# A change to a kernel

A Trainium2 kernel in Tile for eight cores. Each change is traced through the code before it is run; then its result is given, and at the end why.

## The inputs

From the reference program:

~~~python
D_MODEL = 1024
BATCH = 1
SEQ = 1024
DEPTH = 1
CTX_LEN = 256
GRID_W = 64
N_HEADS = 16
N_KV_HEADS = 4
GROUP = N_HEADS // N_KV_HEADS
HEAD_DIM = D_MODEL // N_HEADS
ATTN_WIDTH = N_HEADS * HEAD_DIM
KV_WIDTH = N_KV_HEADS * HEAD_DIM
WINDOW = 128
Q_BLOCK = 128
ROPE_BASE = 10000.0
CONV_WIDTH = D_MODEL
CONV_SIZE = 3
N_EXPERTS = 16
EXPERT_FF = D_MODEL
CAPACITY_FACTOR = 2
N_MOD = 6
IN_WIDTH = ATTN_WIDTH + 2 * KV_WIDTH + 3 * CONV_WIDTH + 2 * D_MODEL
EPS = 1e-6
NEG_INF = -1e30
kernel_name = "hybrid_gated_swa_shortconv_ecmoe_dit"
_drawn_inputs = setup_float32
def setup_float32(seed: int = 0) -> dict:
    key = jax.random.key(0)
    ks = jax.random.split(key, 20)
    f32 = jnp.float32
    def nrm(k, shape, scale):
        return jax.random.normal(k, shape, f32) * scale
    return {
        'x': nrm(ks[0], (BATCH, SEQ, D_MODEL), 1.0),
        'c': nrm(ks[1], (BATCH, D_MODEL), 1.0),
        'ctx': nrm(ks[2], (BATCH, CTX_LEN, D_MODEL), 1.0),
        'c_ctx': nrm(ks[3], (D_MODEL,), 1.0),
        'w_mod': nrm(ks[4], (DEPTH, D_MODEL, N_MOD * D_MODEL), 0.5 * D_MODEL ** -0.5),
        'b_mod': nrm(ks[5], (DEPTH, N_MOD * D_MODEL), 0.02),
        'norm1_g': 1.0 + nrm(ks[6], (DEPTH, D_MODEL), 0.02),
        'w_in': nrm(ks[7], (DEPTH, D_MODEL, IN_WIDTH), D_MODEL ** -0.5),
        'attn_sink': nrm(ks[8], (DEPTH, N_KV_HEADS, GROUP), 0.5),
        'conv_w': nrm(ks[9], (DEPTH, CONV_SIZE, CONV_WIDTH), CONV_SIZE ** -0.5),
        'w_proj_attn': nrm(ks[10], (DEPTH, ATTN_WIDTH, D_MODEL), ATTN_WIDTH ** -0.5),
        'w_proj_conv': nrm(ks[11], (DEPTH, CONV_WIDTH, D_MODEL), CONV_WIDTH ** -0.5),
        'w_out': nrm(ks[12], (DEPTH, D_MODEL, D_MODEL), D_MODEL ** -0.5),
        'norm2_g': 1.0 + nrm(ks[13], (DEPTH, D_MODEL), 0.02),
        'w_router': nrm(ks[14], (DEPTH, D_MODEL, N_EXPERTS), D_MODEL ** -0.5),
        'w_exp_gate': nrm(ks[15], (DEPTH, N_EXPERTS, D_MODEL, EXPERT_FF), D_MODEL ** -0.5),
        'w_exp_up': nrm(ks[16], (DEPTH, N_EXPERTS, D_MODEL, EXPERT_FF), D_MODEL ** -0.5),
        'w_exp_down': nrm(ks[17], (DEPTH, N_EXPERTS, EXPERT_FF, D_MODEL), EXPERT_FF ** -0.5),
        'final_norm_g': 1.0 + nrm(ks[18], (D_MODEL,), 0.02),
    }
def setup_float32(seed=0):
    import zlib
    import numpy as np
    out = dict(_drawn_inputs(seed))
    spreads = {}
    factors = {'ctx': 15.206,
     'b_mod': 2.909,
     'norm1_g': 6.835,
     'attn_sink': 8.0,
     'norm2_g': 43.393,
     'final_norm_g': 8.52,
     'c_ctx': 4.507}
    for name, (base, spread) in spreads.items():
        noise = np.random.default_rng([zlib.crc32(name.encode()), seed]).standard_normal(out[name].shape)
        drawn = base * np.exp(spread * noise) if base else spread * noise
        out[name] = jnp.asarray(drawn.astype(out[name].dtype))
    for name, factor in factors.items():
        out[name] = (out[name] * factor).astype(out[name].dtype)
    return out
def setup_inputs():
    return {k: jnp.asarray(v).astype(jnp.bfloat16) for k, v in setup_float32(0).items()}
~~~

## The kernel

This version passes the check below. Parts that the changes do not touch are left out, as marked.

~~~python
from contextlib import ExitStack
import numpy as np
import ml_dtypes
import concourse.bass as bass
from concourse import mybir
from concourse.libnrt import PhysicalAddress, get_dma_mask_from_physical, logical_to_physical_core_id
bf = mybir.dt.bfloat16
hf = mybir.dt.float16
f32 = mybir.dt.float32
i32 = mybir.dt.int32
ACT = mybir.ActivationFunctionType
OP = mybir.AluOpType
GROUPS = [list(range(8))]
SP = mybir.EngineType.SP
def input_shard_spec():
    C = ("core_a", "core_b", "hbm")
    return {
        "attn_sink": (None, ("core_a", "core_b"), "hbm"),
        "conv_w": (None, None, C),
        "w_exp_gate": (None, C, None, None),
        "w_exp_up": (None, C, None, None),
        "w_exp_down": (None, C, None, None),
    }
def _constants():
    P = np.arange(128)
# ... lines 26 to 46 left out
    iota = np.tile(P.astype(np.float32), (128, 1))
# ... lines 48 to 54 left out
    inv = 10000.0 ** (-np.arange(16, dtype=np.float32) / 16)
    ar = row[:, None] * inv[None]
    ac = col[:, None] * inv[None]
    ang = np.concatenate([ar, ar, ac, ac], axis=1).T
    ang = np.concatenate([ang, ang], axis=0)
    cs = np.stack([np.cos(ang), np.sin(ang)], axis=1).astype(np.float16)
    code = (1023 - (np.arange(8)[None, :] * 128 + P[:, None])).astype(np.int32)
    return cb[:, 128:].copy(), ch, cs, ident, idb, np.repeat(code[:, :, None], 2, axis=2).copy()
def kernel(tc, ins, outs):
    nc = tc.nc
    V, S, G, T = nc.vector, nc.scalar, nc.gpsimd, nc.tensor
# ... lines 66 to 76 left out
    def after_dep(d, refs):
        for a in refs:
            tc.add_manual_dep(d.ins, a.ins.name, mybir.DependencyInfo(mybir.DependencyClass.Sync, mybir.DependencyReason.DATA), reason="pace")
        return d
    def paced(d, depth=3, after=()):
        ref = list(after)
        if len(last_pf) >= depth:
            ref.append(last_pf[-depth])
        after_dep(d, ref)
        last_pf.append(d)
        return d
    MS_MID = {mybir.EngineType.SP, mybir.EngineType.PE, mybir.EngineType.Activation, mybir.EngineType.DVE, mybir.EngineType.Pool}
    MS_ALL = {mybir.EngineType.SP, mybir.EngineType.PE, mybir.EngineType.Activation, mybir.EngineType.DVE, mybir.EngineType.Pool}
    NW1, NW2 = 40, 14
    MS_ATT = {mybir.EngineType.SP, mybir.EngineType.Pool}
    MS_BACK = {mybir.EngineType.SP, mybir.EngineType.PE, mybir.EngineType.Activation, mybir.EngineType.DVE, mybir.EngineType.Pool}
    with tc.sbuf_pool(name="sb", bufs=1) as pool:
# ... lines 94 to 98 left out
        def tl(shape, dt, name, **k):
            return pool.tile(shape, dt, name=name, **k)
        def ts(shape, dt, name, **k):
            return spool.tile(shape, dt, name=name, **k)
# ... lines 103 to 137 left out
        junk = tl([128, 1024], hf, "junk")
        mhalf = tl([128, 2], f32, "mhalf")
        G.memset(mhalf[:], -0.5)
        warm = tl([128, 2], f32, "warm")
        S.activation(out=warm[:], in_=mhalf[:], func=ACT.Tanh)
        def rstd_of(ss, n, w, name):
            ms = tl([n, w], f32, name + "_ms")
            V.tensor_scalar(out=ms[:], in0=ss, scalar1=1.0 / 1024, scalar2=1e-6, op0=OP.mult, op1=OP.add)
            r = tl([n, w], f32, name + "_r")
            G.tensor_tensor(out=r[:], in0=ms[:], in1=mhalf[0:n, 0:w], op=OP.pow)
            return r
        hx = tl([128, 8, 1280], hf, "hx", tag="big4")
# ... lines 150 to 158 left out
        def src_of(i):
            return xr[:, i, :] if i < 8 else cr[:, i - 8, :]
        def stat(i):
            sc_ = ssx[:, i:i + 1]
            if i not in (1, 3, 7):
                S.activation(out=junk[:], in_=src_of(i), func=ACT.Square, accum_out=sc_)
            else:
                jk = wk.tile([128, 1024], bf, name="jk", bufs=1)
                V.scalar_tensor_tensor(out=jk[:], in0=src_of(i), scalar=1.0, in1=src_of(i), op0=OP.mult, op1=OP.mult, accum_out=sc_)
        def rst(p):
            rpair[p] = rstd_of(ssx[:, 2 * p:2 * p + 2], 128, 2, f"rp{p}")
        pm_stack = ExitStack()
        pm = pm_stack.enter_context(tc.psum_pool(name="pm", bufs=2))
        def mm_block(nm, half):
            ps = pm.tile([128, 512], f32, name="mm")
            for k in range(8):
                T.matmul(ps[:], wblk[nm][:, k, :], hx[:, k, half * 512:(half + 1) * 512], start=k == 0, stop=k == 7)
            return ps
# ... lines 177 to 179 left out
        with tc.psum_pool(name="p0", bufs=1) as p0:
            dgs = {}
            def diag(p):
                dg = wk.tile([128, 2, 128], hf, name="dg", bufs=4)
                for j in range(2):
                    V.tensor_scalar(out=dg[:, j, :], in0=idb[:], scalar1=rpair[p][:, j:j + 1], scalar2=None, op0=OP.mult)
                    dgs[2 * p + j] = dg[:, j, :]
            def banks():
                return [p0.tile([128, 512], f32, name="hp", bufs=4) for _ in range(4)]
            def tmm(hp, ks, tiles, col):
                for n, k in enumerate(ks):
                    for i in tiles:
                        T.matmul(hp[n][:, col(n, i):col(n, i) + 128], src_of(i)[:, k * 128:(k + 1) * 128], dgs[i], start=True, stop=True)
            def ev(k, src, dst, w):
                if k % 2 == 0:
                    S.activation(out=dst, in_=src, func=ACT.Identity, scale=A1[:, w, k:k + 1], bias=B1[:, w, k:k + 1])
                else:
                    V.tensor_scalar(out=dst, in0=src, scalar1=A1[:, w, k:k + 1], scalar2=B1[:, w, k:k + 1], op0=OP.mult, op1=OP.add)
            def kv_half(h):
                ps = mm_block("kv", h)
                S.copy(out=kvT[:, h * 512:(h + 1) * 512], in_=ps[:])
            def q_half(h):
                ps = mm_block("q", h)
                S.copy(out=qT[:, h * 512:(h + 1) * 512], in_=ps[:])
            with tc.collective(replica_groups=GROUPS, shared_outs=[mod1[:]], sems=1) as cc:
                stat(0)
                cps = p0.tile([128, 16], bf, name="vps")
# ... lines 207 to 209 left out
                th = tl([128, 16], f32, "th")
                S.activation(out=th[:], in_=cv[:], func=ACT.Tanh, scale=0.5)
                stat(1)
                sl = tl([128, 16], f32, "sl")
                V.scalar_tensor_tensor(out=sl[:], in0=th[:], scalar=1.0, in1=cv[:], op0=OP.add, op1=OP.mult)
                V.tensor_scalar(out=scs[:], in0=sl[:].rearrange("p (w k) -> p k w", w=2), scalar1=0.5, scalar2=None, op0=OP.mult)
                rst(0)
                stat(2)
                stat(3)
                diag(0)
                mps = p0.tile([128, 4], f32, name="mps")
# ... lines 221 to 246 left out
            vps = p0.tile([128, 67], bf, name="vps")
# ... lines 248 to 256 left out
            for w in range(2):
                V.tensor_add(out=B1[:, w, :], in0=m1[:, 0:8, w], in1=bmod[:, 0:8])
                V.tensor_add(out=A1[:, w, :], in0=m1[:, 8:16, w], in1=bmod[:, 8:16])
                V.scalar_tensor_tensor(out=A1[:, w, :], in0=A1[:, w, :], scalar=1.0, in1=n1g, op0=OP.add, op1=OP.mult)
            tmm(hp, range(4), (2, 3), half)
            ev(0, hp[0][:], hx[:, 0, 0:512], 0)
# ... lines 263 to 304 left out
        def load_w(tile_, src):
            for k in range(8):
                paced(nc.sync.dma_start(out=tile_[:, k, :], in_=src[k * 128:(k + 1) * 128, :]))
# ... lines 308 to 344 left out
        nsinks = tl([128, 2], f32, "nsinks")
        V.tensor_scalar(out=nsinks[:], in0=sink[:], scalar1=-1.0, scalar2=None, op0=OP.mult)
        sink8 = tl([128, 2], bf, "sink8")
        V.tensor_scalar(out=sink8[:], in0=sink[:], scalar1=8.0, scalar2=None, op0=OP.mult)
        with tc.psum_pool(name="p1", bufs=2, reuse_waits="tile") as p1:
            def rope_k(h):
                sl_ = slice(h * 512, (h + 1) * 512)
                sp = p1.tile([128, 1024], f32, name="sc")
                T.matmul(sp[:, 0:512], dup, kvT[:, sl_], start=True, stop=True)
                T.matmul(sp[:, 512:1024], rk, kvT[:, sl_], start=True, stop=True)
                t1 = wk.tile([128, 512], hf, name="t1")
                t2 = wk.tile([128, 512], hf, name="t2")
                V.tensor_mul(out=t1[:], in0=sp[:, 0:512], in1=cs[:, 0, sl_])
                V.tensor_mul(out=t2[:], in0=sp[:, 512:1024], in1=cs[:, 1, sl_])
                V.tensor_add(out=kA[0:64, sl_], in0=t1[0:64, :], in1=t2[0:64, :])
                V.tensor_add(out=kB[64:128, sl_], in0=t1[64:128, :], in1=t2[64:128, :])
            def rope_q(h):
                sl_ = slice(h * 512, (h + 1) * 512)
                sp = p1.tile([128, 1024], f32, name="sc")
                T.matmul(sp[:, 0:512], rq, qT[:, sl_], start=True, stop=True)
                t1 = wk.tile([128, 512], hf, name="t1")
                t2 = wk.tile([128, 512], hf, name="t2")
                V.tensor_mul(out=t1[:], in0=qT[:, sl_], in1=cs[:, 0, sl_])
                V.tensor_mul(out=t2[:], in0=sp[:, 0:512], in1=cs[:, 1, sl_])
                V.tensor_add(out=qr[:, sl_], in0=t1[:], in1=t2[:])
            def scores(b, h):
# ... lines 371 to 373 left out
                sp = p1.tile([128, 1024], f32, name="sc")
# ... lines 375 to 380 left out
                sm = wk.tile([128, 641], f32, name="sm")
                nm = wk.tile([128, 1], f32, name="nm", bufs=3)
                V.tensor_tensor_reduce(out=sm[:, n0:n1], in0=sp[:, n0:n1], in1=mask[:, n0:n1], scale=-0.125, scalar=nsinks[:, h:h + 1],
                                       op0=OP.add, op1=OP.min, accum_out=nm[:])
                pp = wk.tile([128, 641], hf, name="pp", bufs=3)
                den = wk.tile([128, 1], f32, name="den", bufs=3)
                S.activation(out=pp[:, n0:n1], in_=sm[:, n0:n1], func=ACT.Exp, bias=nm[:], scale=-1.0, accum_out=den[:])
                return pp, den
            ons = {}
            def keys_of(b):
                return range(1 if b == 0 else 0, 4 if b == 7 else 5)
            def st_b(b, h, pp):
                js = keys_of(b)
                pt = p1.tile([128, 5, 128], hf, name="pt", bufs=1)
                for j in js:
                    T.transpose(pt[:, j, :], pp[:, j * 128 + (j == 4):(j + 1) * 128 + (j == 4)], ident)
                pT = wk.tile([128, 5, 128], hf, name="pT")
                S.copy(out=pT[:, js[0]:js[-1] + 1, :], in_=pt[:, js[0]:js[-1] + 1, :])
                return pT
            def st_c(b, h, pT, den):
                js = keys_of(b)
                if h == 0:
                    on_t = wk.tile([128, 128], hf, name="on")
                    po_t = p1.tile([128, 256], f32, name="po", bufs=1)
                    ons[b] = (on_t, po_t)
                on, opq = ons[b]
                vt = [b - 1, b, 8, 9, b + 1]
                for j in js:
                    T.matmul(opq[:, h * 64:(h + 1) * 64], pT[:, j, :], vn[:, vt[j], :], start=j == js[0], stop=j == js[-1])
                V.reciprocal(out=den[:], in_=den[:])
                V.tensor_scalar(out=on[:, h * 64:(h + 1) * 64], in0=opq[:, h * 64:(h + 1) * 64], scalar1=den[:], scalar2=1.0 / 64, op0=OP.mult, op1=OP.mult)
            def st_d(b):
                ot = ons[b][1][:, 128:192].bitcast(hf)
                T.transpose(ot, ons[b][0][:], ident)
                V.tensor_copy(out=oT[:, b * 128:(b + 1) * 128], in_=ot)
            def ctx_stats():
                stat(8)
                stat(9)
                rst(4)
                diag(4)
            def ctx_tr(n):
                ps = pm.tile([128, 512], f32, name="mm")
                for kk in range(2):
                    for i in (8, 9):
                        c0 = kk * 256 + (i - 8) * 128
                        T.matmul(ps[:, c0:c0 + 128], src_of(i)[:, (2 * n + kk) * 128:(2 * n + kk + 1) * 128], dgs[i], start=True, stop=True)
                for kk in range(2):
                    k = 2 * n + kk
                    S.activation(out=hx[:, k, 1024:1280], in_=ps[:, kk * 256:(kk + 1) * 256], func=ACT.Identity, scale=A1[:, 1, k:k + 1], bias=B1[:, 1, k:k + 1])
            def ctx_kv():
                ps = pm.tile([128, 512], f32, name="mm")
                for k in range(8):
                    T.matmul(ps[:, 0:256], wblk["kv"][:, k, :], hx[:, k, 1024:1280], start=k == 0, stop=k == 7)
                S.copy(out=kvT[:, 1024:1280], in_=ps[:, 0:256])
            def ctx_keys():
                pd = pm.tile([128, 512], f32, name="mm")
                T.matmul(pd[:, 0:256], dup, kvT[:, 1024:1280], start=True, stop=True)
                S.copy(out=kA[0:64, 1024:1280], in_=pd[0:64, 0:256])
                S.copy(out=kB[64:128, 1024:1280], in_=pd[64:128, 0:256])
            def values():
                for g in range(2):
                    vp = p1.tile([128, 5, 128], hf, name="pt", bufs=1)
                    for j in range(5):
                        T.transpose(vp[:, j, :], kvT[:, (g * 5 + j) * 128:(g * 5 + j + 1) * 128], ident)
                    V.tensor_copy(out=vn[:, g * 5:g * 5 + 5, :], in_=vp[:, :, 64:128])
            def f_c(h):
                ps = mm_block("c", h)
                return lambda: S.copy(out=cT[:, h * 512:(h + 1) * 512], in_=ps[:])
            def f_u(h):
                ps = mm_block("u", h)
                return lambda: V.tensor_mul(out=zT[:, 1 + h * 512:1 + (h + 1) * 512], in0=ps[:], in1=cT[:, h * 512:(h + 1) * 512])
            def f_conv(h, i):
                lo, hi = h * 512, (h + 1) * 512
                def run():
                    if i == 0:
                        V.tensor_scalar(out=cT[:, lo:hi], in0=zT[:, 1 + lo:1 + hi], scalar1=convw[:, 1:2], scalar2=None, op0=OP.mult)
                        V.scalar_tensor_tensor(out=cT[:, lo:hi], in0=zT[:, lo:hi], scalar=convw[:, 0:1], in1=cT[:, lo:hi], op0=OP.mult, op1=OP.add)
                    else:
                        V.scalar_tensor_tensor(out=cT[:, lo:hi], in0=zT[:, 2 + lo:2 + hi], scalar=convw[:, 2:3], in1=cT[:, lo:hi], op0=OP.mult, op1=OP.add)
                return run
            def f_b(h):
                ps = mm_block("b", h)
                return lambda: V.scalar_tensor_tensor(out=yT[:, h * 512:(h + 1) * 512], in0=ps[:], scalar=1.0 / 64, in1=cT[:, h * 512:(h + 1) * 512], op0=OP.mult, op1=OP.mult)
            def f_g(g, h):
                ps = mm_block(f"g{g}", h)
                def run():
                    tg = wk.tile([128, 512], f32, name="tg")
                    S.activation(out=tg[:], in_=ps[:], func=ACT.Tanh, scale=0.5)
                    V.tensor_scalar(out=gts[:, g, h * 512:(h + 1) * 512], in0=tg[:], scalar1=0.5, scalar2=0.5, op0=OP.mult, op1=OP.add)
                return run
            def f_m2():
                mps2 = pm.tile([128, 512], f32, name="mm")
                for i in range(4):
                    for k in range(8):
                        T.matmul(mps2[:, i:i + 1], wm2[:, k, i * 128:(i + 1) * 128], scs[:, k, 0:1], start=k == 0, stop=k == 7)
                return lambda: V.tensor_copy(out=msend2[:], in_=mps2[:, 0:4])
            def f_prep():
                V.tensor_add(out=mv[:], in0=m2[:].rearrange("p r i -> p (r i)"), in1=bmod[:, 16:48])
                V.scalar_tensor_tensor(out=A2[:], in0=mv[:, 16:24], scalar=1.0, in1=n2g, op0=OP.add, op1=OP.mult)
                V.tensor_copy(out=mvb[:], in_=mv[:])
                for k in range(8):
                    V.tensor_scalar(out=wr32[:, k, :], in0=wr[:, k, :], scalar1=A2[:, k:k + 1], scalar2=None, op0=OP.mult)
                V.tensor_copy(out=wr2[:, :, 0:16], in_=wr32[:])
                V.tensor_sub(out=wr2[:, :, 16:32], in0=wr32[:], in1=wr2[:, :, 0:16])
                V.tensor_copy(out=wrb[:], in_=wr[:])
            def f_bc(dst, off):
                gp = pm.tile([128, 512], f32, name="mm")
                gh = gp[:].bitcast(hf)
                for k in range(8):
                    T.transpose(gh[:, k * 128:(k + 1) * 128], mvb[:, off + k:off + k + 1].broadcast_to([128, 128]), ident)
                return lambda: S.copy(out=dst[:], in_=gh)
            def f_lgB():
                lb = pm.tile([128, 512], f32, name="mm")
                for k in range(8):
                    T.matmul(lb[:, 0:16], mvb[:, 8 + k:9 + k].broadcast_to([128, 128]), wrb[:, k, :], start=k == 0, stop=k == 7)
                return lambda: V.tensor_copy(out=lgB[:], in_=lb[:, 0:16])
            def f_xT():
                gp = pm.tile([128, 512], f32, name="mm")
                gh = gp[:].bitcast(bf)
                for k in range(8):
                    T.transpose(gh[:, k * 128:(k + 1) * 128], x_own[:, k * 128:(k + 1) * 128], idb[:])
                return lambda: S.activation(out=xTo[:], in_=gh.rearrange("p (k t) -> p k t", k=8), func=ACT.Copy, scale=1.0 / 64)
            sps = {}
            def f_s(h, ms_):
                if ms_[0] == 0:
                    sps[h] = pm.tile([128, 512], f32, name="mm")
                ps = sps[h]
                for m in ms_:
                    for f in range(8):
                        T.matmul(ps[:, m * 128:(m + 1) * 128], wpc[:, f, (h * 4 + m) * 128:(h * 4 + m + 1) * 128], r_y[:, f, :], start=f == 0, stop=f == 7)
            def f_s_ev(h):
                ps = sps[h]
                V.tensor_mul(out=mcs[h][:], in0=ps[:].rearrange("p (m t) -> p m t", m=4),
                             in1=r_g[:].rearrange("p r j t -> p (r j) t")[:, 8 + h * 4:12 + h * 4, :])
            with tc.collective(replica_groups=GROUPS, shared_outs=[m2[:], r_g[:], r_y[:], r_o[:]], sems=4) as cc:
                def send_m2():
                    i0 = cc.remote_dma_broadcast_einops(m2[:], msend2[:], remote_sem=cc.sems[0], repeat="R p f -> S p R f")
                    cc.wait_inc(cc.sems[0], i0, acquire=[m2[:]])
                def send_y():
                    i0 = cc.remote_dma_broadcast_einops(r_y[:], yT[:].rearrange("p (s t) -> p s t", s=8), remote_sem=cc.sems[1], rearrange="R p S t -> S p R t")
                    cc.wait_inc(cc.sems[1], i0, acquire=[r_y[:]])
                def send_g():
                    i1 = cc.remote_dma_broadcast_einops(r_g[:], gts[:].rearrange("p j (s t) -> p j s t", s=8), remote_sem=cc.sems[2], rearrange="R p j S t -> S p R j t")
                    cc.wait_inc(cc.sems[2], i1, acquire=[r_g[:]])
# ... lines 525 to 535 left out
                def later(*fs):
                    return lambda: (lambda: [f() for f in fs])
# ... lines 538 to 594 left out
        with tc.collective(replica_groups=GROUPS, shared_outs=[aff[:], xall[:], rko[:]], sems=5) as cc:
            with tc.psum_pool(name="p2", bufs=1, reuse_waits="tile") as p2:
                lg = p2.tile([128, 16], f32, name="lg")
                sqp = p2.tile([128, 16], f32, name="ssq")
                gat = r_g[:].rearrange("p r j t -> p (r j) t")
                for lo, hi in ((0, 4), (4, 6), (6, 8)):
                    aps = p2.tile([128, 4, 128], f32, name="aps", bufs=2)
# ... lines 602 to 604 left out
                    ma = wk.tile([128, 4, 128], hf, name="ma")
# ... lines 606 to 608 left out
                def oproj(e, ms_):
                    if ms_[0] == 0:
                        opt[e] = p2.tile([128, 128], f32, name="ops", bufs=3)
                    for m in ms_:
                        T.matmul(opt[e][:], wo[:, m, e * 128:(e + 1) * 128], mT[:, m, :], start=m == 0, stop=m == 7)
                for e in range(3):
                    oproj(e, range(0, 4))
                def logits(e):
                    for i in range(2):
                        T.matmul(lg[:], xs[:, e, :], wr2[:, e, 16 * i:16 * i + 16], start=e == 0 and i == 0, stop=e == 7 and i == 1)
                    T.matmul(sqp[:, 0:1], sq[:, e, :], ones[:], start=e == 0, stop=e == 7)
                xp = p2.tile([128, 1024], hf, name="tp")
                for e in range(8):
                    oproj(e, range(4, 8) if e < 3 else range(8))
                    V.scalar_tensor_tensor(out=xs[:, e, :], in0=opt[e][:], scalar=mv[:, e:e + 1], in1=xTo[:, e, :], op0=OP.mult, op1=OP.add)
                    if e < 7:
                        S.activation(out=sq[:, e, :], in_=xs[:, e, :], func=ACT.Square)
                    else:
                        V.tensor_mul(out=sq[:, e, :], in0=xs[:, e, :], in1=xs[:, e, :])
                    if e >= 4:
                        logits(e - 4)
                for e in range(4, 7):
                    logits(e)
                    for k in range(2 * e - 8, 2 * e - 6):
                        T.transpose(xp[:, k * 128:(k + 1) * 128], xs[:, k, :], ident)
                logits(7)
                msq = tl([128, 1], f32, "ms2")
                V.tensor_scalar(out=msq[:], in0=sqp[:, 0:1], scalar1=1.0 / 1024, scalar2=1e-6 / 4096, op0=OP.mult, op1=OP.add)
                r2 = tl([128, 1], f32, "r2")
                G.tensor_tensor(out=r2[:], in0=msq[:], in1=mhalf[:, 0:1], op=OP.pow)
                for k in range(6, 8):
                    xtr = T.transpose(xp[:, k * 128:(k + 1) * 128], xs[:, k, :], ident)
                def warm_pe(pool_tile, n, refs=()):
                    for i in range(n):
                        d = T.matmul(pool_tile[:, 0:128], idb[:], idb[:], start=True, stop=True)
                        if i == 0:
                            after_dep(d, refs)
                gt = p2.tile([128, 4, 128], f32, name="aps", bufs=2)
                gh = gt[:].rearrange("p a b -> p (a b)").bitcast(hf)
                for k in range(8):
                    g_ = T.transpose(gh[:, k * 128:(k + 1) * 128], mvb[:, 24 + k:25 + k].broadcast_to([128, 128]), ident)
                    after_dep(g_, [xtr])
                    xtr = g_
                warm_pe(p2.tile([128, 128], f32, name="ops", bufs=3), NW1, [xtr])
                S.activation(out=xn2[:, 0:128], in_=xp[:, 0:128], func=ACT.Copy, scale=r2[:])
                lgs = tl([128, 16], f32, "lgs")
                V.scalar_tensor_tensor(out=lgs[:], in0=lg[:], scalar=r2[:], in1=lgB[:], op0=OP.mult, op1=OP.add)
                lmx = tl([128, 1], f32, "lmx")
                V.reduce_max(out=lmx[:], in_=lgs[:], axis=mybir.AxisListType.X, negate=True)
                V.tensor_scalar(out=xn2[:, 128:512], in0=xp[:, 128:512], scalar1=r2[:], scalar2=None, op0=OP.mult)
                lsm = tl([128, 1], f32, "lsm")
                S.activation(out=affs[:], in_=lgs[:], func=ACT.Exp, bias=lmx[:], accum_out=lsm[:])
                lri = tl([128, 1], f32, "lri")
                V.reciprocal(out=lri[:], in_=lsm[:])
                V.tensor_scalar(out=affs[:], in0=affs[:], scalar1=lri[:], scalar2=1e-30, op0=OP.mult, op1=OP.max)
                S.activation(out=xn2[:, 512:1024], in_=xp[:, 512:1024], func=ACT.Copy, scale=r2[:])
                S.activation(out=xnew[:], in_=xp[:], func=ACT.Copy, scale=64.0)
                S.copy(out=g2bc[:], in_=gh)
            ms.close()
            ms.enter_context(tc.manual_schedule(engines=MS_BACK))
            def send_x(sem, lo, hi):
                inc = cc.remote_dma_broadcast_einops(xall[:, :, lo:hi], xn2[:, lo:hi], remote_sem=cc.sems[sem], repeat="R p d -> S p R d")
                cc.wait_inc(cc.sems[sem], inc, acquire=[xall[:, :, lo:hi]])
            send_x(4, 0, 128)
            i0 = cc.remote_dma_broadcast_einops(aff[:], affs[:].rearrange("p (s e) -> p s e", s=8), remote_sem=cc.sems[0], rearrange="R p S e -> S p R e")
            cc.wait_inc(cc.sems[0], i0, acquire=[aff[:]])
            send_x(1, 128, 512)
            send_x(3, 512, 1024)
            x_send = cc.last_trigger
            we["d", 1] = tl([128, 8, 1024], bf, "wd1", tag="big2")
            last_pf.extend([x_send] * 3)
            for k in range(5, 8):
                paced(nc.sync.dma_start(out=we["d", 0][:, k, :], in_=ins["w_exp_down"][0, 0][k * 128:(k + 1) * 128, :]))
            load_w(we["g", 1], ins["w_exp_gate"][0, 1])
            load_w(we["u", 1], ins["w_exp_up"][0, 1])
            load_w(we["d", 1], ins["w_exp_down"][0, 1])
            ppool = stage.enter_context(tc.psum_pool(name="p5", bufs=1, reuse_waits="tile"))
            def bank(tag):
                return ppool.tile([128, 512], f32, name="b" + tag, tag=tag)
            key = tl([128, 8, 2], f32, "key")
            nkey = tl([128, 8, 2], f32, "nkey")
            ki = key[:].bitcast(i32)
            V.scalar_tensor_tensor(out=ki, in0=aff[:].bitcast(i32), scalar=-1024, in1=code[:], op0=OP.bitwise_and, op1=OP.bitwise_or)
            V.tensor_scalar(out=nkey[:], in0=key[:], scalar1=-1.0, scalar2=None, op0=OP.mult)
            junk3 = ts([128, 8, 128], bf, "junk3", tag="sq")
            twos = tl([128, 1], f32, "twos")
            G.memset(twos[:], 2.0)
            rank1 = [[tl([128, 1], f32, f"rank1{e}{R}") for R in range(8)] for e in range(2)]
            rank = [[tl([128, 1], f32, f"rank{e}{R}") for R in range(8)] for e in range(2)]
            oh = ts([128, 2, 8, 128], hf, "oh", tag="oh")
            xe = [[ts([128, 4, 128], hf, f"xe{e}{i}") for i in range(2)] for e in range(2)]
            bA = lambda i: bank(f"A{i}")
            bB = lambda i: bank(f"B{i}")
            bD = lambda i: bank(f"d{i}")
            kbs = [[(bA, bD)[e](i) for i in range(2)] for e in range(2)]
            for e in range(2):
                for R in range(8):
                    T.transpose(kbs[e][R // 4][:, R % 4 * 128:(R % 4 + 1) * 128], key[:, R, e:e + 1].broadcast_to([128, 128]), id32[:])
            warm_pe(bank("c0"), NW2)
            def ranks(e):
                def onehot(R):
                    (G if R in (0, 2, 4) else V).tensor_scalar(out=ohr(e, R), in0=iota2 if R < 4 else iota3, scalar1=rank1[e][R][:], scalar2=rank[e][R][:], op0=OP.subtract, op1=OP.is_equal)
                for R in range(8):
                    js = slice(R % 2 * 512, R % 2 * 512 + 512)
                    S.activation(out=junk[:, js], in_=kbs[e][1][:], func=ACT.Sign, bias=nkey[:, R, e:e + 1], accum_out=rank1[e][R][:])
                    V.scalar_tensor_tensor(out=junk3[:].rearrange("p a b -> p (a b)")[:, js], in0=kbs[e][0][:], scalar=key[:, R, e:e + 1], in1=twos[:].broadcast_to([128, 512]),
                                           op0=OP.is_gt, op1=OP.mult, accum_out=rank[e][R][:])
                    if R > 0:
                        onehot(R - 1)
                onehot(7)
            def ohr(e, R):
                return oh[:, e, R, :]
            def disp(e):
                xp_ = [bank("c" + str(i)) for i in range(2)]
                seq = [(R, 0) for R in range(4)] + [(R, 1) for R in range(4)] + [(R, i) for R in range(4, 8) for i in range(2)]
                for R, i in seq:
                    for d in range(4):
                        T.matmul(xp_[i][:, d * 128:(d + 1) * 128], xall[:, R, (4 * i + d) * 128:(4 * i + d + 1) * 128], ohr(e, R), start=R == 0 and d == 0, stop=R == 7 and d == 3)
                for d in range(4):
                    for i in range(2):
                        xv, k = xp_[i][:, d * 128:(d + 1) * 128], 4 * i + d
                        if i == 0:
                            V.tensor_scalar(out=xe[e][i][:, d, :], in0=xv, scalar1=A2[:, k:k + 1], scalar2=B2[:, k:k + 1], op0=OP.mult, op1=OP.add)
                        else:
                            S.activation(out=xe[e][i][:, d, :], in_=xv, func=ACT.Identity, scale=A2[:, k:k + 1], bias=B2[:, k:k + 1])
            def rank_out(e):
                for R in range(8):
                    G.tensor_tensor(out=rank[e][R][:], in0=rank[e][R][:], in1=rank1[e][R][:], op=OP.add)
                    G.tensor_scalar(out=rks[:, R, e:e + 1], in0=rank[e][R][:], scalar1=512.0 if R < 4 else 511.0, scalar2=0.5, op0=OP.add, op1=OP.mult)
            ye = ts([128, 2, 1024], hf, "ye")
            yall = [tl([128, 8, 1024], hf, "yall0", tag="big1"), None]
            ohn = ts([128, 16, 128], hf, "ohn")
            ohT = ts([128, 16, 128], hf, "ohT")
            ss3 = tl([128, 4], f32, "ss3")
            xf = ts([128, 1024], f32, "xf")
            fin = ts([128, 1024], bf, "fin")
            hTs = [ts([128, 8, 128], hf, f"hT{e}", tag=("mT", "xs")[e]) for e in range(2)]
            def gate_up(e, g, get):
                gend = []
                ap, up = (get(i)[:].rearrange("p (m t) -> p m t", m=4) for i in range(2))
                for pst, w in ((ap, we["g", e]), (up, we["u", e])):
                    if g == 0 and pst is ap:
                        for n, d in enumerate((0, 4, 1, 5, 2, 6, 3, 7)):
                            for m in range(4):
                                mm = T.matmul(pst[:, m, :], w[:, d, m * 128:(m + 1) * 128], xe[e][d // 4][:, d % 4, :], start=n == 0 and m == 0, stop=n == 7 and m == 3)
                        gend.append(mm)
                        continue
                    for m in range(4):
                        for d in range(8):
                            T.matmul(pst[:, m, :], w[:, d, (g * 4 + m) * 128:(g * 4 + m + 1) * 128], xe[e][d // 4][:, d % 4, :], start=d == 0, stop=d == 7)
                def run():
                    th_ = wk.tile([128, 4, 128], f32, name="tg")
                    after_dep(S.activation(out=th_[:], in_=ap, func=ACT.Tanh, scale=0.5), gend)
                    t_ = wk.tile([128, 4, 128], f32, name="tg2")
                    V.scalar_tensor_tensor(out=t_[:], in0=th_[:], scalar=1.0, in1=ap, op0=OP.add, op1=OP.mult)
                    V.scalar_tensor_tensor(out=hTs[e][:, g * 4:g * 4 + 4, :], in0=t_[:], scalar=1.0 / 128, in1=up, op0=OP.mult, op1=OP.mult)
                return run
            def down(e, yp, cols):
                lo, hi = cols
                for f in range(8):
                    T.matmul(yp, hTs[e][:, f, :], we["d", e][:, f, lo:hi], start=f == 0, stop=f == 7)
                V.tensor_mul(out=ye[:, e, lo:hi], in0=yp, in1=g2bc[:, lo:hi])
            ranks(0)
            disp(0)
            fin00 = gate_up(0, 0, bB)
            ranks(1)
            rank_out(0)
            rank_out(1)
            fin01 = gate_up(0, 1, bA)
            fin00()
            i0 = cc.remote_dma_broadcast_einops(rko[:], rks[:], remote_sem=cc.sems[2], rearrange="R p S e -> S p R e")
            cc.wait_inc(cc.sems[2], i0, acquire=[rko[:]])
        fin01()
        disp(1)
        with tc.collective(replica_groups=GROUPS, shared_outs=[yall[0][:]], sems=2) as cc:
            for h in range(2):
                hs = slice(h * 512, (h + 1) * 512)
                y0 = bank(f"B{h}")
                down(0, y0[:], (h * 512, (h + 1) * 512))
                i0 = cc.remote_dma_broadcast_einops(yall[0][:, :, hs], ye[:, 0, hs], remote_sem=cc.sems[h], repeat="R p d -> S p R d")
                cc.wait_inc(cc.sems[h], i0, acquire=[yall[0][:, :, hs]])
        for i in range(16):
            V.tensor_scalar(out=ohn[:, i, :], in0=iota, scalar1=rko[:].rearrange("p r e -> p (r e)")[:, i:i + 1], scalar2=affs[:, i:i + 1], op0=OP.is_equal, op1=OP.mult)
        yall[1] = tl([128, 8, 1024], hf, "yall1", tag="big3")
        fall = tl([128, 8, 1024], bf, "fall", tag="big0")
        with tc.collective(replica_groups=GROUPS, shared_outs=[yall[1][:], fall[:]], sems=7) as cc:
            fin10 = gate_up(1, 0, bA)
            for h in range(2):
                tph = bank(f"c{h}")[:].bitcast(hf)
                for i in range(8):
                    T.transpose(tph[:, i * 128:(i + 1) * 128], ohn[:, h * 8 + i, :], ident)
                S.copy(out=ohT[:, h * 8:h * 8 + 8, :], in_=tph.rearrange("p (i t) -> p i t", i=8))
            fin10()
            accq = [t_[:, 0:256] for t_ in (bank("c0"), bank("c1"), bA(0), bA(1))]
            def comb0(q):
                for R in range(8):
                    T.matmul(accq[q], ohT[:, 2 * R, :], yall[0][:, R, q * 256:(q + 1) * 256], start=R == 0, stop=False)
            fin11 = gate_up(1, 1, bB)
            comb0(0)
            fin11()
            comb0(1)
            for q in range(4):
                qs = slice(q * 256, (q + 1) * 256)
                y1 = bank(("B0", "B1", "d0", "d1")[q])
                down(1, y1[:, 0:256], (q * 256, (q + 1) * 256))
                i0 = cc.remote_dma_broadcast_einops(yall[1][:, :, qs], ye[:, 1, qs], remote_sem=cc.sems[q], repeat="R p d -> S p R d")
                cc.wait_inc(cc.sems[q], i0, acquire=[yall[1][:, :, qs]])
            comb0(2)
            comb0(3)
            for q in range(4):
                qs = slice(q * 256, (q + 1) * 256)
                av = accq[q]
                for R in range(8):
                    T.matmul(av, ohT[:, 2 * R + 1, :], yall[1][:, R, qs], start=False, stop=R == 7)
                V.scalar_tensor_tensor(out=xnew[:, qs], in0=av, scalar=64.0, in1=xnew[:, qs], op0=OP.mult, op1=OP.add)
                S.activation(out=junk[:, qs], in_=xnew[:, qs], func=ACT.Square, accum_out=ss3[:, q:q + 1])
                if q == 3:
                    ss3s = tl([128, 1], f32, "ss3s")
                    s012 = tl([128, 1], f32, "s012")
                    V.reduce_sum(out=s012[:], in_=ss3[:, 0:3], axis=mybir.AxisListType.X)
                    V.tensor_scalar(out=s012[:], in0=s012[:], scalar1=1024e-6, scalar2=None, op0=OP.add)
                V.tensor_mul(out=xf[:, qs], in0=xnew[:, qs], in1=fg_bc[:, qs])
            V.tensor_scalar(out=ss3s[:], in0=ss3[:, 3:4], scalar1=s012[:], scalar2=1.0 / 1024, op0=OP.add, op1=OP.mult)
            r3 = tl([128, 1], f32, "r3_r")
            G.tensor_tensor(out=r3[:], in0=ss3s[:], in1=mhalf[:, 0:1], op=OP.pow)
            cuts = (0, 256, 640, 1024)
            V.tensor_scalar(out=fin[:, 0:256], in0=xf[:, 0:256], scalar1=r3[:], scalar2=None, op0=OP.mult)
            S.activation(out=fin[:, 640:1024], in_=xf[:, 640:1024], func=ACT.Copy, scale=r3[:])
            V.tensor_scalar(out=fin[:, 256:640], in0=xf[:, 256:640], scalar1=r3[:], scalar2=None, op0=OP.mult)
            ov = outs[0][0].rearrange("(r p) d -> p r d", p=128)
            for arm in tc.SwitchCoreId([mybir.EngineType.Pool, SP]):
                r = arm.logical % 8
                ph = [logical_to_physical_core_id(arm.logical - r + i, arm.node_id_4) for i in range(8)]
                dst = PhysicalAddress.from_phys(ph[0], node_id=arm.node_id_4)
                masks = [get_dma_mask_from_physical(p, ph[0]) for p in ph]
                total = sum(bin(m).count("1") for m in masks)
                for h in range(3):
                    hs = slice(cuts[h], cuts[h + 1])
                    cc.remote_dma(fall[:, r, hs], fin[:, hs], remote_sem=cc.sems[4 + h], pid=dst.pnc, routing_id=dst.rid, dma_engine_mask=masks[r])
                if r == 0:
                    for h in range(3):
                        hs = slice(cuts[h], cuts[h + 1])
                        cc.wait_inc(cc.sems[4 + h], total, acquire=[fall[:, :, hs]])
                        nc.sync.dma_start(out=ov[:, :, hs], in_=fall[:, :, hs])
        stage.close()
        ms.close()
~~~

## The check

Each version is built for the chip and then run in the instruction-level simulator with its race detector on. The run must end, and the outputs must be finite and agree with the reference within bounds. A version can fail by a data race, a semaphore race, a deadlock, NaN or inf, wrong values, a read of memory that it has not written, or a refusal by the build. The simulator fills memory that was never written with NaN and refuses most reads of bytes that still belong to an earlier tile. Tile gives a tile its slot at its first write; tiles of one tag take their slots in the order in which the code first writes them, while other ready work may be reordered; a deadlock over slots is found when the kernel is built.

## Change 1, to the kernel above

~~~diff
--- before.py
+++ after.py
@@ -830,7 +830,7 @@
                 V.tensor_mul(out=xf[:, qs], in0=xnew[:, qs], in1=fg_bc[:, qs])
             V.tensor_scalar(out=ss3s[:], in0=ss3[:, 3:4], scalar1=s012[:], scalar2=1.0 / 1024, op0=OP.add, op1=OP.mult)
             r3 = tl([128, 1], f32, "r3_r")
-            G.tensor_tensor(out=r3[:], in0=ss3s[:], in1=mhalf[:, 0:1], op=OP.pow)
+            G.tensor_scalar(out=r3[:], in0=ss3s[:], scalar1=-0.5, scalar2=None, op0=OP.pow)
             cuts = (0, 256, 640, 1024)
             V.tensor_scalar(out=fin[:, 0:256], in0=xf[:, 0:256], scalar1=r3[:], scalar2=None, op0=OP.mult)
             S.activation(out=fin[:, 640:1024], in_=xf[:, 640:1024], func=ACT.Copy, scale=r3[:])
~~~

### Trace

1. The diff has one hunk, in the final-norm tail. It replaces `G.tensor_tensor(out=r3[:], in0=ss3s[:], in1=mhalf[:, 0:1], op=OP.pow)` by `G.tensor_scalar(out=r3[:], in0=ss3s[:], scalar1=-0.5, scalar2=None, op0=OP.pow)`. It touches `r3` ([128, 1] f32, SBUF), `ss3s` ([128, 1] f32, SBUF) and drops one read of `mhalf`. No PSUM bank, semaphore, tag or index changes.

2. Value. `G.memset(mhalf[:], -0.5)` fills both columns of `mhalf` with -0.5, so the old result was ss3s ** -0.5 per partition. The new form has op0 applied as in0 op scalar1, hence ss3s ** -0.5. Could the operand order be reversed, giving (-0.5) ** ss3s? Other lines fix the order: `V.tensor_scalar(out=lgs...` is not available as evidence, but in `ranks` the line `op0=OP.subtract, op1=OP.is_equal` on `iota2` with `scalar1=rank1[e][R][:]` also runs on G and V alike, and there is no reverse flag. For that line either order of the subtraction could be meant, so it does not settle the question alone.

3. Correction to step 2: there is no `V.tensor_scalar(out=lgs...` line in the kernel; the `lgs` line is a `scalar_tensor_tensor`, `op0=OP.mult`, which is commutative. The usable evidence is `ki`: `scalar=-1024 ... op0=OP.bitwise_and`, commutative too, and `op0=OP.is_gt` in `ranks`, `in0=kbs[e][0][:]`, `scalar=key[:, R, e:e + 1]`, which counts keys greater than the own key. A rank counts larger keys, so in0 stands on the left. The order is in0 op scalar, and the power is ss3s ** -0.5.

4. Domain. Can ss3s be zero or negative? `ss3` columns 0 to 3 are sums of squares from `accum_out=ss3[:, q:q + 1]`. `s012` sums three of them and adds 1024e-6; `ss3s` is (ss3[:,3] + s012) / 1024, at least 1e-6. A positive base with exponent -0.5 gives at most 1000. No NaN or inf arises here.

5. Legality on the engine. Does GpSimd take `tensor_scalar` with a float immediate? `rank_out` has `G.tensor_scalar(out=rks[:, R, e:e + 1], ..., scalar1=512.0 ..., scalar2=0.5, op0=OP.add, op1=OP.mult)`, with [128, 1] operands and immediates. With `scalar2=None` the V forms are used throughout, such as `V.tensor_scalar(out=nkey[:], ... scalar1=-1.0, scalar2=None, op0=OP.mult)`. Pow as an ALU op on G is used by `rstd_of`, `r2` and the old `r3`, through tensor_tensor. Whether pow is accepted in the tensor_scalar form on this engine is not stated by the Trainium skill; no printed line bars it, and the ALU op type is one enum, `OP`, for both forms. Both operands are in SBUF: `ss3s` and `r3` come from `tl`, the SBUF pool, so the rule that GpSimd cannot reach PSUM is kept.

6. Ordering. `ss3s` is written by V just before; the read on G is a tracked tile access, as it was in the old line, so Tile emits the V-to-G wait. `r3` is then read by V (`fin[:, 0:256]`, `fin[:, 256:640]`) and by S (`scale=r3[:]`), the same three readers. The instruction count on G is unchanged, so the manual schedule holds the same place.

7. Liveness. Does the lost read release `mhalf` early? It is an untagged `bufs=1` tile under the name "mhalf"; its last read becomes `r2`'s pow. No other printed tile takes that tag, so no tile is written into its slot. The early `warm` activation and the `rstd_of` reads stay as they were.

8. Shape and dtype. Input, output are [128, 1] f32 with one element per partition; the immediate is fp32, per the Trainium skill's page on DVE scalar operands, which says an instruction immediate is fp32 whatever the other scalar's dtype, though that page speaks of the Vector engine. -0.5 is exact in fp32, so the same power is formed. Two SBUF inputs become one, so G needs less of the read port; no new contention.

9. Weighing. The riskiest new item is pow with an immediate in G's tensor_scalar. Its engine form is supported by the `rks` line, its op by the `r2` line, and its value by `mhalf` being memset to -0.5. Left-out lines do not bear on it. No fault in ordering, space, values or memory was found, so the forecast is a pass, with a small residue for a refusal by the build of that op form.

Verdict before the run: it passes the check (chance of passing: 90 in 100).

### Result

The version was refused by the build.

~~~text
AssertionError: tensor_scalar on nc.gpsimd: op0=pow and op1=bypass must each be one of bypass, add, subtract, mult, max, min, is_equal, is_gt, is_ge, is_le, is_lt, the Pool engine's TENSOR_SCALAR op set (neuron-cc: NCC_IXCG966 "Instruction engine check failed (Pool)"; a bit-vector op pair is a Vector-engine-only form there, NCC_IBIR766). not_equal and the bit-vector ops run on nc.vector.tensor_scalar; divide, pow, mod and abs_max on neither engine's tensor_scalar
~~~

## Why change 1 failed

Another version passed the same check. Against the failing version:

~~~diff
--- before.py
+++ after.py
@@ -806,6 +806,7 @@
             fin11 = gate_up(1, 1, bB)
             comb0(0)
             fin11()
+            S.activation(out=warm[:, 0:1], in_=twos[:], func=ACT.Sqrt)
             comb0(1)
             for q in range(4):
                 qs = slice(q * 256, (q + 1) * 256)
@@ -826,11 +827,11 @@
                     ss3s = tl([128, 1], f32, "ss3s")
                     s012 = tl([128, 1], f32, "s012")
                     V.reduce_sum(out=s012[:], in_=ss3[:, 0:3], axis=mybir.AxisListType.X)
-                    V.tensor_scalar(out=s012[:], in0=s012[:], scalar1=1024e-6, scalar2=None, op0=OP.add)
+                    V.tensor_scalar(out=s012[:], in0=s012[:], scalar1=1.0 / 1024, scalar2=1e-6, op0=OP.mult, op1=OP.add)
                 V.tensor_mul(out=xf[:, qs], in0=xnew[:, qs], in1=fg_bc[:, qs])
-            V.tensor_scalar(out=ss3s[:], in0=ss3[:, 3:4], scalar1=s012[:], scalar2=1.0 / 1024, op0=OP.add, op1=OP.mult)
+            S.activation(out=ss3s[:], in_=ss3[:, 3:4], func=ACT.Sqrt, scale=1.0 / 1024, bias=s012[:])
             r3 = tl([128, 1], f32, "r3_r")
-            G.tensor_scalar(out=r3[:], in0=ss3s[:], scalar1=-0.5, scalar2=None, op0=OP.pow)
+            V.reciprocal(out=r3[:], in_=ss3s[:])
             cuts = (0, 256, 640, 1024)
             V.tensor_scalar(out=fin[:, 0:256], in0=xf[:, 0:256], scalar1=r3[:], scalar2=None, op0=OP.mult)
             S.activation(out=fin[:, 640:1024], in_=xf[:, 640:1024], func=ACT.Copy, scale=r3[:])
~~~

The changed line `G.tensor_scalar(out=r3[:], in0=ss3s[:], scalar1=-0.5, scalar2=None, op0=OP.pow)` issues `pow` as a `tensor_scalar` on `nc.gpsimd`. The builder compares op0 and op1 with a fixed list for that instruction on that engine. The absent second op counts as `bypass`, which is listed; `pow` is not, so the assertion fires while the kernel is being built. The message adds that `pow` runs on neither engine's `tensor_scalar`, so the same line on `nc.vector` would also be refused.

The deciding rule, that the legal ops depend on engine and instruction together, comes from the message.

The kernel before the change computed the same power by `G.tensor_tensor(out=r3[:], in0=ss3s[:], in1=mhalf[:, 0:1], op=OP.pow)`, with the exponent as a tensor memset to -0.5; it passed the check in that form.

In the passing version the second of the two hunks removes the refused line. The same hunk forms sqrt(ss3[:,3]/1024 + s012), where `s012` becomes the three-column sum over 1024 plus 1e-6, and then `V.reciprocal`. That is the same root-mean-square inverse, so the refused form is gone rather than silenced.

On a chip. The build refuses this version, so no program exists and nothing reaches a chip.

The trace in hindsight. Step 5 went wrong. It let "the ALU op type is one enum, `OP`, for both forms" and "no printed line bars it" stand as support. Its G evidence for pow was `tensor_tensor` only, and its G `tensor_scalar` evidence was `OP.add` and `OP.mult` in `rank_out` (step 2 had named `OP.subtract` and `OP.is_equal` in `onehot`); the two were joined without a line showing the pair. The printed hint was `mhalf`: a tile memset to -0.5 and fed as `in1` to every printed pow, in `rstd_of`, `r2` and `r3`, where an immediate would have been simpler.

Step 9 repeated the joined argument. Step 2 cited a `V.tensor_scalar(out=lgs...` line that does not exist, which step 3 corrected. Step 6 called the three consumers of `r3` "readers"; that count, two on V and one on S, is right.

To carry over. When a change moves an ALU op to another instruction form on the same engine, check that op for that exact engine and form; the op in `tensor_tensor` and other ops in `tensor_scalar` do not show it. A constant kept in a tile where an immediate would do is a reason to suspect that the immediate form is barred.
